# A change to a kernel

A Trainium2 kernel in Tile. Each change is traced through the code before it is run; then its result is given, and at the end why.

## The inputs

From the reference program:

~~~python
D_MODEL = 2048
BATCH = 1
SEQ = 512
DEPTH = 1
GRID_W = 64
MIX_DIM = D_MODEL
CONV_DIM = MIX_DIM // 2
NA_HEADS = 16
NA_HEAD_DIM = 64
NA_DIM = NA_HEADS * NA_HEAD_DIM
CONV_K = 31
WIN_H = 8
WIN_W = 16
IN_COLS = 2 * CONV_DIM + 3 * NA_DIM
D_FF = 5632
FFN_K = 3
EPS = 1e-6
kernel_name = "hybrid_conformer_conv_natten_convffn"
_drawn_inputs = setup_inputs
def setup_inputs(seed: int = 0) -> dict:
    key = jax.random.key(seed)
    ks = jax.random.split(key, 18)
    L = DEPTH
    def nrm(k, shape, scale):
        return jax.random.normal(k, shape, jnp.float32) * scale
    return {
        "x": nrm(ks[0], (BATCH, SEQ, D_MODEL), 1.0),
        "attn_norm_g": 1.0 + nrm(ks[1], (L, D_MODEL), 0.02),
        "w_in": nrm(ks[2], (L, D_MODEL, IN_COLS), D_MODEL ** -0.5),
        "conv_dw_w": nrm(ks[3], (L, CONV_K, CONV_DIM), CONV_K ** -0.5),
        "conv_dw_b": nrm(ks[4], (L, CONV_DIM), 0.02),
        "conv_ln_g": 1.0 + nrm(ks[5], (L, CONV_DIM), 0.02),
        "conv_ln_b": nrm(ks[6], (L, CONV_DIM), 0.02),
        "rpb": nrm(ks[7], (L, NA_HEADS, 2 * WIN_H - 1, 2 * WIN_W - 1), 0.1),
        "conv_out_g": 1.0 + nrm(ks[8], (L, CONV_DIM), 0.02),
        "na_out_g": 1.0 + nrm(ks[9], (L, NA_DIM), 0.02),
        "w_out": nrm(ks[10], (L, MIX_DIM, D_MODEL), MIX_DIM ** -0.5),
        "ffn_norm_g": 1.0 + nrm(ks[11], (L, D_MODEL), 0.02),
        "w_up": nrm(ks[12], (L, D_MODEL, 2 * D_FF), D_MODEL ** -0.5),
        "ffn_dw_w": nrm(ks[13], (L, FFN_K, 2 * D_FF), FFN_K ** -0.5),
        "ffn_dw_b": nrm(ks[14], (L, 2 * D_FF), 0.02),
        "w_down": nrm(ks[15], (L, D_FF, D_MODEL), D_FF ** -0.5),
        "final_norm_g": 1.0 + nrm(ks[16], (D_MODEL,), 0.02),
    }
def setup_inputs(seed=0):
    import zlib
    import numpy as np
    out = dict(_drawn_inputs(seed))
    spreads = {}
    factors = {'conv_dw_b': 2.711,
     'conv_ln_g': 4.234,
     'conv_ln_b': 4.912,
     'conv_out_g': 5.575,
     'na_out_g': 5.259,
     'ffn_norm_g': 5.03,
     'ffn_dw_b': 5.051,
     'final_norm_g': 2.902}
    for name, (base, spread) in spreads.items():
        noise = np.random.default_rng([zlib.crc32(name.encode()), seed]).standard_normal(out[name].shape)
        drawn = base * np.exp(spread * noise) if base else spread * noise
        out[name] = __import__('jax').numpy.asarray(drawn.astype(out[name].dtype))
    for name, factor in factors.items():
        out[name] = (out[name] * factor).astype(out[name].dtype)
    return out
~~~

## The kernel

This version passes the check below.

~~~python
from contextlib import ExitStack, contextmanager
import numpy as np
import concourse.bass as bass
import concourse.tile as tile
from concourse import mybir
from concourse.masks import make_identity
from concourse._compat import with_exitstack
F32 = mybir.dt.float32
F32R = mybir.dt.float32r
AF = mybir.ActivationFunctionType
ALU = mybir.AluOpType
AX = mybir.AxisListType
P = 128
D = 2048
S = 512
GW = 64
CONV = 1024
HEADS = 16
DH = 64
NA = 1024
CK = 31
WH = 8
WW = 16
FF = 5632
EPS = 1e-6
KD = D // P
NC_ = CONV // P
NP_ = HEADS // 2
NF = FF // P
U = 8
PAD = CK // 2
KW = 32
BLK = 16
NB = GW // BLK
KC0 = [0, 8, 24, 32]
H = S // 2
CH = 4
NCH = NF // CH
NT = 79
NR = 7
AHEAD = 3
STAT_AT = 1
IDLE = 9
NW = 4
NEG = -1.0e30
ORDER = "aaqaqaqaaqaqaqqq"
NORM_AT = 5
RA_AFTER = 5
PCOLS = [("g1", KD), ("dww", NC_ * CK), ("dwb", NC_), ("lng", NC_), ("lnb", NC_), ("cog", NC_),
         ("nag", NC_), ("g2", KD), ("fww", 2 * NF * 3), ("fwb", 2 * NF), ("g3", KD)]
POFF = {}
_o = 0
for _n, _w in PCOLS:
    POFF[_n] = _o
    _o += _w
NPAR = _o
@with_exitstack
def layer(ctx: ExitStack, tc: tile.TileContext, xT, w_in, w_out, w_up, w_down, par, tab, out):
    nc = tc.nc
    consts = ctx.enter_context(tc.tile_pool(name="consts", bufs=1))
    wpool = ctx.enter_context(tc.tile_pool(name="w", bufs=3))
    tp = ctx.enter_context(tc.tile_pool(name="t", bufs=NT))
    sm = ctx.enter_context(tc.tile_pool(name="sm", bufs=2))
    dram = ctx.enter_context(tc.tile_pool(name="dram", bufs=1, space=bass.MemoryType.DRAM))
    psm = ctx.enter_context(tc.tile_pool(name="psm", bufs=3, space=bass.MemoryType.PSUM))
    psa = ctx.enter_context(tc.tile_pool(name="psa", bufs=1, space=bass.MemoryType.PSUM))
    @contextmanager
    def shifted(by):
        at = tc.cur_priority
        tc.cur_priority = max(at + by, 0)
        yield
        tc.cur_priority = at + (tc.cur_priority - max(at + by, 0))
    def t2(name, dt=F32):
        return tp.tile([P, S], dt, tag="t2k", name=name)
    def t4(shape, name):
        return wpool.tile(shape, F32, tag="raw", name=name, bufs=NR)
    pin = tc.keep_in_program_order
    g1 = consts.tile([P, KD], F32, name="g1")
    pin(nc.scalar.dma_start(g1, par[:, POFF["g1"]:POFF["g1"] + KD]))
    prm = consts.tile([P, NPAR], F32, name="prm")
    def pc(name, i):
        o = POFF[name] + i
        return prm[:, o:o + 1]
    ones = consts.tile([P, P], F32, name="ones")
    nc.vector.memset(ones, 1.0)
    ident = consts.tile([P, P], F32, name="ident")
    make_identity(nc, ident)
    def raw_unit(src, n):
        raw = t4([P, U * P], "raw")
        return raw, nc.sync.dma_start(raw[:, :n], src)
    def parts(raw, n):
        hi = wpool.tile([P, U * P], F32R, tag="whi", name="whi", bufs=NW)
        lo = wpool.tile([P, U * P], F32R, tag="wlo", name="wlo", bufs=NW)
        i = nc.scalar.activation(hi[:, :n], raw[:, :n], AF.Copy)
        j = nc.vector.tensor_sub(lo[:, :n], raw[:, :n], hi[:, :n].bitcast(F32))
        return hi, lo, i, j
    def unit(src, n):
        return parts(raw_unit(src, n)[0], n)[:2]
    def mm3(ps, w, wk, mh, ml, start, stop):
        hi, lo = w[:2]
        a = slice(wk * P, (wk + 1) * P)
        nc.tensor.matmul(ps, hi[:, a], mh, start=start, stop=False)
        nc.tensor.matmul(ps, hi[:, a], ml, start=False, stop=False)
        return nc.tensor.matmul(ps, lo[:, a], mh, start=False, stop=stop)
    steps, asteps = [], []
    def tick(behind):
        for todo in (steps, asteps):
            while todo:
                try:
                    with tc.issue_after(behind.ins):
                        next(todo[0])
                    break
                except StopIteration:
                    todo.pop(0)
    plan, made = [], []
    def weights():
        at = weights.at
        weights.at += 1
        while len(made) < min(at + 1 + AHEAD, len(plan)):
            made.append(plan[len(made)]())
        return made[at]
    weights.at = 0
    def split(src, g, name):
        h, l = t2(name + "h", F32R), t2(name + "l", F32R)
        nc.scalar.activation(h, src, AF.Copy, scale=g)
        nc.vector.scalar_tensor_tensor(l, src, g, h.bitcast(F32), op0=ALU.mult, op1=ALU.subtract)
        return h, l
    def sum_sq(acc, src, first, to=slice(0, S)):
        if first:
            nc.scalar.activation(acc, src, AF.Square)
        else:
            q = t2("sq")[:, to]
            nc.scalar.activation(q, src, AF.Square)
            nc.vector.tensor_add(acc, acc, q)
    def rsqrt_steps(accs, n, name, to=slice(0, S), keep=True):
        if not isinstance(accs, tuple):
            accs = accs,
        m = (to.stop - to.start) // P
        ps = psa.tile([P, 2, S], F32, tag="sc", name="st")[:, 0]
        for i in range(m):
            for acc in accs:
                nc.tensor.matmul(ps[:, i:i + 1], acc[:, to.start + i * P:to.start + (i + 1) * P], ones[:, 0:1],
                                 start=acc is accs[0], stop=acc is accs[-1])
        v, r, y = (sm.tile([P, S // P], F32, tag="rs" + c, name="rs" + c)[:, :m] for c in "vry")
        nc.vector.tensor_scalar(v, ps[:, :m], 1.0 / n, EPS, op0=ALU.mult, op1=ALU.add)
        nc.scalar.activation(r, v, AF.Sqrt)
        nc.vector.reciprocal(r, r)
        nc.vector.scalar_tensor_tensor(y, r, -0.5, r, op0=ALU.mult, op1=ALU.mult)
        nc.vector.tensor_mul(y, y, v)
        nc.vector.scalar_tensor_tensor(y, y, 1.5, r, op0=ALU.add, op1=ALU.mult)
        dg = t2("dg")
        for i in range(m):
            nc.vector.tensor_scalar(dg[:, i * P:(i + 1) * P], ident, y[:, i:i + 1], None, op0=ALU.mult)
        yield
        ps = psa.tile([P, 2, S], F32, tag="sc", name="st")[:, 0]
        nc.tensor.matmul(ps[:, :m * P], ones, dg[:, :m * P], start=True, stop=True)
        if not keep:
            return ps[:, :m * P]
        res = t2(name)
        nc.scalar.activation(res[:, to], ps[:, :m * P], AF.Copy)
        return res
    def rsqrt_value(g):
        while True:
            try:
                next(g)
            except StopIteration as e:
                return e.value
    xs, x1 = [], []
    acc1 = t2("acc1")
    early = [[], []]
    def piece(u, j, c0, c1):
        if c0 == 0:
            early[j].append((t4([P, U * P], "raw"), wpool.tile([P, U * P], F32R, tag="whi", name="whi", bufs=NW),
                             wpool.tile([P, U * P], F32R, tag="wlo", name="wlo", bufs=NW)))
        n = (NC_, 0)[j]
        raw, hi, lo = (t[:, c0 * P:c1 * P] for t in early[j][u])
        pin(nc.sync.dma_start(raw, w_in[n, :, (u * U + c0) * P:(u * U + c1) * P]))
        pin(nc.scalar.activation(hi, raw, AF.Copy))
        pin(nc.vector.tensor_sub(lo, raw, hi.bitcast(F32)))
    idle = consts.tile([P, 1], F32, name="idle")
    pin(nc.scalar.activation(idle, ones[:, 0:1], AF.Square))
    ps = psa.tile([P, S], F32, tag="po", name="idle")
    for _ in range(IDLE):
        pin(nc.tensor.matmul(ps[:, :P], ones, ones, start=True, stop=True))
    pieces = {k: [(u, j, c0, c1) for j in range(2)]
              for k, u, c0, c1 in ((0, 0, 0, 2), (2, 0, 2, 4), (4, 0, 4, 8), (6, 1, 0, 4), (9, 1, 4, 8))}
    for k in range(KD):
        x1.append(t2("x"))
        last = pin(nc.sync.dma_start(x1[k], xT[k]))
        h, l = t2("xh", F32R), t2("xl", F32R)
        pin(nc.scalar.activation(h, x1[k], AF.Copy, scale=g1[:, k:k + 1]))
        pin(nc.vector.scalar_tensor_tensor(l, x1[k], g1[:, k:k + 1], h.bitcast(F32), op0=ALU.mult, op1=ALU.subtract))
        xs.append((h, l))
        for c in pieces.get(k, ()):
            piece(*c)
    with tc.issue_after(last.ins):
        nc.sync.dma_start(prm, par)
    a_, q_ = iter(range(NC_)), iter(range(NP_))
    for step in ORDER:
        i = next(a_ if step == "a" else q_)
        for n in ((NC_ + i, i) if step == "a" else (2 * NC_ + j * NP_ + i for j in range(3))):
            for u in range(KD // U):
                plan.append(lambda n=n, u=u: unit(w_in[n, :, u * U * P:(u + 1) * U * P], U * P))
    del plan[:4]
    for half in range(2):
        for d in range(KD):
            plan.append(lambda half=half, d=d: unit(w_out[half, d], U * P))
    rstd, late = [], []
    def stats1():
        for k in range(KD):
            sum_sq(acc1, x1[k], k == 0)
            if k % 4 == 3:
                yield
        for _ in range(STAT_AT):
            yield
        rstd.append((yield from rsqrt_steps(acc1, D, "rstd1")))
    steps.append(stats1())
    def project(n):
        ps = psm.tile([P, S], F32, tag="mm", name="pj")
        for u in range(KD // U):
            w = weights()
            for k in range(U):
                kk = u * U + k
                m = mm3(ps, w, k, xs[kk][0], xs[kk][1], kk == 0, kk == KD - 1)
            tick(m)
            while late and rstd:
                late.pop(0)()
        return ps
    def project_first():
        while len(made) < AHEAD:
            made.append(plan[len(made)]())
        both = [psa.tile([P, S], F32, tag="tr", name="pj", bufs=2) for _ in range(2)]
        for kk in range(KD):
            for j in range(2):
                m = mm3(both[j], early[j][kk // U][1:], kk % U, xs[kk][0], xs[kk][1], kk == 0, kk == KD - 1)
            if kk % 4 == 3:
                tick(m)
        return both
    ys, ypair = [], []
    def glu(i):
        pg, pv = project_first() if i == 0 else (project(NC_ + i), project(i))
        late.append(lambda: gated(i, pg, pv))
    def gated(i, pg, pv):
        g = t2("gate")
        nc.vector.tensor_mul(g, pg, rstd[0])
        nc.scalar.activation(g, g, AF.Sigmoid)
        nc.vector.tensor_mul(g, g, rstd[0])
        h = t2("ch")
        nc.vector.tensor_mul(h, pv, g)
        with shifted(600):
            if i % 2 == 0:
                ypair.append(t4([P, 2, S], "y"))
            y = ypair[-1][:, i % 2]
            o = POFF["dww"] + i * CK
            nc.vector.tensor_scalar(y, h, prm[:, o + PAD:o + PAD + 1], pc("dwb", i), op0=ALU.mult, op1=ALU.add)
            for j in range(CK):
                if j != PAD:
                    a, b = max(PAD - j, 0), S + min(PAD - j, 0)
                    nc.vector.scalar_tensor_tensor(y[:, a:b], h[:, a + j - PAD:b + j - PAD], prm[:, o + j:o + j + 1],
                                                   y[:, a:b], op0=ALU.mult, op1=ALU.add)
            ys.append(y)
    ma, ra = [], []
    def group_a():
        yield
        yield
        acc = t2("acc")
        nc.vector.tensor_add(acc, ys[0], ys[1])
        for i in range(2, NC_):
            nc.vector.tensor_add(acc, acc, ys[i])
        yield
        ps = psa.tile([P, 2, S], F32, tag="sc", name="st")[:, 0]
        nc.tensor.matmul(ps, ones, acc, start=True, stop=True)
        mu = t2("mu")
        nc.vector.tensor_scalar(mu, ps, 1.0 / CONV, None, op0=ALU.mult)
        acc = t2("acc")
        for i in range(NC_):
            nc.vector.tensor_sub(ys[i], ys[i], mu)
            sum_sq(acc, ys[i], i == 0)
        yield
        yield
        r = yield from rsqrt_steps(acc, CONV, "rln")
        acc = t2("acc")
        for i in range(NC_):
            nc.vector.tensor_mul(ys[i], ys[i], r)
            nc.scalar.activation(ys[i], ys[i], AF.Silu, scale=pc("lng", i), bias=pc("lnb", i))
            ma.append(split(ys[i], pc("cog", i), "ma"))
        for i in range(NC_):
            sum_sq(acc, ys[i], i == 0)
        for _ in range(RA_AFTER):
            yield
        ra.append((yield from rsqrt_steps(acc, CONV, "ra")))
    aos = []
    acc_na = t2("accna")
    def grid(t, c0, w):
        return t.rearrange("p (r c) -> p r c", c=GW)[:, :, c0:c0 + w]
    def qkv(p):
        got = []
        for j, nm in enumerate("qkv"):
            ps = project(2 * NC_ + j * NP_ + p)
            if nm == "q":
                t = t2(nm)
                by = "p (r b c) -> p r b c"
                nc.vector.tensor_mul(t.rearrange("p (b r c) -> p r b c", b=NB, r=WH),
                                     ps.rearrange(by, b=NB, r=WH), rstd[0].rearrange(by, b=NB, r=WH))
            elif nm == "k":
                t = t2(nm)
                nc.vector.tensor_mul(t, ps, rstd[0])
            else:
                t = [t2("vw").rearrange("p (b k) -> p b k", b=2) for _ in range(NB // 2)]
                for b in range(NB):
                    nc.vector.tensor_mul(t[b // 2][:, b % 2].rearrange("p (r c) -> p r c", c=KW), grid(ps, KC0[b], KW),
                                         grid(rstd[0], KC0[b], KW))
            got.append(t)
        return got
    def attend(p, q, k, v):
        hps = [slice(j * DH, (j + 1) * DH) for j in range(2)]
        vt = []
        for half in range(2):
            ps = psa.tile([P, 4, P], F32, tag="tr", name="trv", bufs=2)
            for c in range(4):
                nc.tensor.transpose(ps[:, c, :], v[half][:, c // 2, c % 2 * P:(c % 2 + 1) * P], ident)
            t = t2("vt").rearrange("p (c k) -> p c k", c=4)
            nc.scalar.activation(t, ps, AF.Copy)
            vt.append(t)
        po = psa.tile([P, S], F32, tag="po", name="po")
        soft = []
        def scores(b0):
            both = psa.tile([P, 2, 2, 2 * P], F32, tag="sc", name="sc")
            for i in range(2):
                b = b0 + i
                for j, hp in enumerate(hps):
                    m = nc.tensor.matmul(both[:, j, i, :], q[hp, b * P:(b + 1) * P], grid(k, KC0[b], KW)[hp],
                                         start=True, stop=True)
                    if i or j:
                        pin(m)
            for j in range(2):
                tb = t2("tab").rearrange("p (i k) -> p i k", i=2)
                i = nc.sync.dma_start(tb, tab[2 * p + j][:, b0 // 2:b0 // 2 + 2])
                if p == 0:
                    pin(i)
                s = t2("s").rearrange("p (i k) -> p i k", i=2)
                nc.vector.scalar_tensor_tensor(s, both[:, j], DH ** -0.5, tb, op0=ALU.mult, op1=ALU.add)
                nm = sm.tile([P, 2], F32, tag="nm", name="nm")
                nc.vector.tensor_reduce(nm, s, axis=AX.X, op=ALU.max, negate=True)
                su = sm.tile([P, 2], F32, tag="su", name="su")
                for i in range(2):
                    nc.scalar.activation(s[:, i], s[:, i], AF.Exp, bias=nm[:, i:i + 1], accum_out=su[:, i:i + 1])
                nc.vector.reciprocal(su, su)
                for i in range(2):
                    nc.scalar.activation(s[:, i], s[:, i], AF.Copy, scale=su[:, i:i + 1])
                soft.append(s)
        pts = []
        def turn():
            pts.clear()
            for j in range(2):
                s = soft.pop(0)
                ps = psa.tile([P, 4, P], F32, tag="tr", name="trp", bufs=2)
                for i in range(2):
                    for ch in range(2):
                        m = nc.tensor.transpose(ps[:, 2 * i + ch, :], s[:, i, ch * P:(ch + 1) * P], ident)
                        if i or j or ch:
                            pin(m)
                pt = t2("pt").rearrange("p (c k) -> p c k", c=4)
                nc.scalar.activation(pt, ps, AF.Copy)
                pts.append(pt)
        def values(b0):
            for i in range(2):
                b = b0 + i
                for ch in range(2):
                    for j in (1, 0):
                        hp = hps[j]
                        m = nc.tensor.matmul(grid(po, b * BLK, BLK)[hp], vt[b // 2][:, 2 * (b % 2) + ch, hp],
                                             pts[j][:, 2 * i + ch, :], start=(ch == 0), stop=(ch == 1))
                        if (i, ch, j) != (0, 0, 1):
                            pin(m)
        yield
        scores(0)
        yield
        yield
        if p < NORM_AT:
            turn()
            yield
            values(0)
            scores(2)
            yield
        else:
            scores(2)
            turn()
            yield
            values(0)
        yield
        turn()
        yield
        values(2)
        ao = t2("ao")
        nc.scalar.activation(ao, po, AF.Copy)
        aos.append(ao)
        sum_sq(acc_na, ao, p == 0)
        yield
    p, n = -1, 0
    for step in ORDER:
        if step == "a":
            if n < 2:
                with tc.issue_after(last.ins):
                    glu(n)
            else:
                glu(n)
            n += 1
            continue
        p += 1
        steps.append(attend(p, *qkv(p)))
        if p == NORM_AT:
            asteps.append(group_a())
    x2 = []
    for d in range(KD):
        xk = t2("x2")
        nc.sync.dma_start(xk, xT[d])
        x2.append(xk)
    def out_half(m, read):
        for d in range(KD):
            w = weights()
            ps = psm.tile([P, S], F32, tag="mm", name="po2")
            for k in range(U):
                i = mm3(ps, w, k, m[k][0], m[k][1], k == 0, k == U - 1)
            tick(i)
            read(d, ps)
    mb, wait = [], []
    def norm_b():
        r = yield from rsqrt_steps(acc_na, NA, "rna")
        for i in range(NP_):
            nc.vector.tensor_mul(aos[i], aos[i], r)
            mb.append(split(aos[i], pc("nag", i), "mb"))
            if i % 2:
                yield
    def read_a(d, ps):
        wait.append((d, ps))
        while ra and wait:
            d, ps = wait.pop(0)
            t = t2("oa")
            nc.vector.tensor_mul(t, ps, ra[0])
            nc.vector.tensor_add(x2[d], x2[d], t)
    steps.append(norm_b())
    assert len(ma) == NC_
    out_half(ma, read_a)
    assert not steps and not asteps and not wait
    sq2 = [dram.tile([P, S], F32, name=f"sq2{i}") for i in range(2)]
    xd = [dram.tile([P, S], F32, name=f"x2d{d}") for d in range(KD)]
    comb = [[] for _ in range(7)]
    def halves(src, c):
        t = t2("xc", F32R)
        nc.scalar.activation(t[:, :H], src, AF.Copy)
        nc.vector.tensor_sub(t[:, H:], src, t[:, :H].bitcast(F32))
        comb[c].append(t)
    def after(d, ps):
        nc.vector.tensor_add(x2[d], x2[d], ps)
        nc.sync.dma_start(xd[d], x2[d])
        q = t2("sq")
        nc.scalar.activation(q, x2[d], AF.Square)
        if d < 2:
            nc.gpsimd.dma_start(sq2[d], q)
        else:
            nc.gpsimd.dma_start(sq2[d % 2], q, accum_op=ALU.add)
        if d % 2 == 0:
            return
        b = []
        for i in (d - 1, d):
            t = t2("b")
            nc.scalar.activation(t, x2[i], AF.Copy, scale=pc("g2", i))
            b += [t[:, :H], t[:, H:]]
        b11, b12, b21, b22 = b
        t = t2("t")
        t1, t2_ = t[:, :H], t[:, H:]
        nc.vector.tensor_sub(t1, b11, b12)
        nc.vector.scalar_tensor_tensor(t2_, b22, -1.0, t1, op0=ALU.mult, op1=ALU.subtract)
        t = t2("t")
        t3, t4_ = t[:, :H], t[:, H:]
        nc.vector.tensor_sub(t3, b22, b12)
        nc.vector.scalar_tensor_tensor(t4_, t2_, -1.0, b21, op0=ALU.mult, op1=ALU.subtract)
        for c, f in enumerate((t4_, t1, t3, b11, t2_, b21, b22)):
            halves(f, c)
    rstd2 = []
    fwn = consts.tile([P, 3 * NF], F32, name="fwn")
    with tc.issue_after(last.ins):
        nc.vector.tensor_scalar(fwn, prm[:, POFF["fww"] + 3 * NF:POFF["fww"] + 6 * NF], -1.0, None, op0=ALU.mult)
    def stats2():
        acc2, q = t2("acc2"), t2("sq")
        nc.sync.dma_start(acc2, sq2[0])
        nc.sync.dma_start(q, sq2[1])
        yield
        nc.vector.tensor_add(acc2, acc2, q)
        rstd2.append((yield from rsqrt_steps(acc2, D, "rstd2")))
    def factors(f):
        def load(q):
            a[q] = raw_unit(w_up[f, q], U * P)[0]
            return a[q]
        def make(c):
            if c == 0:
                return load(A22)
            if c == 1:
                a["s"] = t4([P, U * P], "ws")
                add(a["s"], load(A21), a[A22])
            elif c == 2:
                add(a[A21], a[A21], load(A11))
                return a[A21]
            elif c == 3:
                return a[A11]
            elif c == 4:
                add(a["s"], a["s"], a[A11])
            elif c == 5:
                return load(A12)
            else:
                add(a["s"], a["s"], a[A12])
            return a["s"]
        a = {}
        return [lambda c=c: parts(make(c), U * P)[:2] for c in range(7)]
    A11, A21, A22, A12 = range(4)
    add = nc.vector.tensor_add
    def down_units(c, i, at):
        n = U // CH
        if not c:
            return ()
        if c < NCH - 1:
            return {3: (4 * i,), 6: (4 * i + n,)}.get(at, ())
        return {(1, 3): (0,), (1, 6): (2,), (2, 3): (4,), (2, 6): (6,), (3, 6): range(8, KD, n)}.get((i, at), ())
    def down_weights(f0, d0):
        return w_down[:, (f0 * KD + d0 * CH) * P:(f0 * KD + d0 * CH + U) * P]
    for c in range(NCH):
        for i in range(CH):
            for at, make in enumerate(factors(c * CH + i)):
                plan.append(make)
                for d0 in down_units(c, i, at):
                    plan.append(lambda c=c, d0=d0: unit(down_weights((c - 1) * CH, d0), U * P))
    out_half(mb, after)
    steps.append(stats2())
    def up(f, between):
        def product(c):
            w = weights()
            ps = (psa.tile([P, S], F32, tag="po", name="pu") if c == 6 else
                  psm.tile([P, S], F32, tag="mm", name="pu"))
            for k in range(U):
                hi, lo = (w[i][:, k * P:(k + 1) * P] for i in range(2))
                m = comb[c][k]
                wide = lambda: nc.tensor.matmul(ps, hi, m, start=k == 0, stop=k == U - 1)
                low = lambda: nc.tensor.matmul(ps[:, H:], lo, m[:, :H], start=False, stop=False)
                if k < U - 1:
                    wide()
                    i = low()
                else:
                    low()
                    i = wide()
            tick(i)
            between(c)
            return ps[:, :H], ps[:, H:]
        def copy(to, ps):
            nc.scalar.activation(to, ps, AF.Copy)
        def pair(name):
            return t2(name).rearrange("p (i t) -> p i t", i=2)
        def both(x):
            return x.unsqueeze(1).broadcast_to([P, 2, H])
        vv, low = pair("vv"), pair("pl")
        for i in range(2):
            m, l = product(i)
            copy(vv[:, i], m)
            copy(low[:, i], l)
        m7, l = product(2)
        add(vv, vv, low)
        low = pair("pl")
        copy(low[:, 0], l)
        m1, l = product(3)
        copy(low[:, 1], l)
        uu, v = pair("uu"), pair("vl")
        u, u2 = uu[:, 0], uu[:, 1]
        add(u2, m7, low[:, 0])
        add(v, vv, both(u2))
        m6, l = product(4)
        add(u, m1, low[:, 1])
        low = pair("pl")
        copy(low[:, 0], l)
        add(u2, u, m6)
        m2, l = product(5)
        add(u2, u2, low[:, 0])
        add(v, v, both(u2))
        add(vv[:, 1], vv[:, 1], u2)
        low, g = pair("pl"), pair("g")
        copy(low[:, 0], l)
        add(g[:, 0], u, m2)
        m3, l = product(6)
        copy(low[:, 1], l)
        add(g[:, 1], vv[:, 1], m3)
        add(g, g, low)
        g, v = (t.rearrange("p i t -> p (i t)") for t in (g, v))
        return g, v
    def up_apart(f, between):
        def product(c):
            w = weights()
            ps = (psa.tile([P, S], F32, tag="po", name="pu") if c == 6 else
                  psm.tile([P, S], F32, tag="mm", name="pu"))[:, :H]
            for k in range(U):
                m = comb[c][k]
                i = mm3(ps, w, k, m[:, :H], m[:, H:], k == 0, k == U - 1)
            tick(i)
            between(c)
            return ps
        vv, v, uu, g = (t2(n).rearrange("p (i t) -> p i t", i=2) for n in ("vv", "vl", "uu", "g"))
        both = lambda x: x.unsqueeze(1).broadcast_to([P, 2, H])
        for i in range(2):
            nc.scalar.activation(vv[:, i], product(i), AF.Copy)
        u, u2 = uu[:, 0], uu[:, 1]
        add(v, vv, both(product(2)))
        nc.scalar.activation(u, product(3), AF.Copy)
        add(u2, u, product(4))
        add(v, v, both(u2))
        add(vv[:, 1], vv[:, 1], u2)
        add(g[:, 0], u, product(5))
        add(g[:, 1], vv[:, 1], product(6))
        return tuple(t.rearrange("p i t -> p (i t)") for t in (g, v))
    def conv3(a, n):
        y = t2("uy")
        o = POFF["fww"] + 3 * n
        w, o = (prm, o) if n < NF else (fwn, o - POFF["fww"] - 3 * NF)
        nc.scalar.activation(y, a, AF.Identity, scale=w[:, o + 1:o + 2], bias=pc("fwb", n))
        nc.vector.scalar_tensor_tensor(y[:, 1:], a[:, :S - 1], w[:, o:o + 1], y[:, 1:], op0=ALU.mult, op1=ALU.add)
        nc.vector.scalar_tensor_tensor(y[:, :S - 1], a[:, 1:], w[:, o + 2:o + 3], y[:, :S - 1],
                                       op0=ALU.mult, op1=ALU.add)
        return y
    def hidden(f, between):
        g, v = (up_apart if f < CH else up)(f, between)
        nc.vector.tensor_mul(g, g, rstd2[0])
        nc.vector.tensor_mul(v, v, rstd2[0])
        g, v = conv3(g, f), conv3(v, NF + f)
        nc.scalar.activation(g, g, AF.Silu)
        nc.vector.tensor_mul(g, g, v)
        return g
    def in_two(g):
        h, l = t2("hh", F32R), t2("hl", F32R)
        nc.scalar.activation(h, g, AF.Copy)
        nc.vector.tensor_sub(l, g, h.bitcast(F32))
        return h, l
    def down(hs, ds, wide=False):
        for d0 in ds:
            w = weights()
            for d in range(d0, d0 + U // CH):
                ps = (psm.tile([P, S], F32, tag="mm", name="pd") if wide and d % 5 > 1 else
                      psa.tile([P, S], F32, tag="tr", name="pd", bufs=2))
                for k in range(CH):
                    mm3(ps, w, (d - d0) * CH + k, *hs[k], k == 0, k == CH - 1)
                t = t2("pdc")
                nc.scalar.activation(t, ps, AF.Copy)
                nc.gpsimd.dma_start(xd[d], t, accum_op=ALU.add)
    pend = None
    for c in range(NCH):
        hs = []
        for i in range(CH):
            last = c == NCH - 1 and i == CH - 1
            hs.append(hidden(c * CH + i, lambda at: None if last else down(pend, down_units(c, i, at))))
        hs = [in_two(h) for h in hs]
        if not last:
            pend = hs
    n = CH
    x2, ws = [], []
    def reload(d):
        x2.append(t2("x2"))
        nc.sync.dma_start(x2[d], xd[d])
    def last_weights(d0):
        raw, _ = raw_unit(down_weights(NF - CH, d0), U * P)
        for i in range(2):
            h, l = t2("dh", F32R), t2("dl", F32R)
            o = slice(i * n * P, (i + 1) * n * P)
            nc.scalar.activation(h, raw[:, o], AF.Copy)
            nc.vector.tensor_sub(l, raw[:, o], h.bitcast(F32))
            ws.append((h, l))
    for d in range(KD // 2):
        reload(d)
    for d in down_units(NCH - 1, CH - 1, 6):
        down(pend, (d,), wide=True)
        last_weights(len(ws))
        last_weights(len(ws))
    for d in range(KD // 2, KD):
        reload(d)
    def finish(d, r, to, apart=False):
        o = t2("fin").rearrange("p (i t) -> p i t", i=2)
        for i in range(2):
            x, g = x2[d + i][:, to], pc("g3", d + i)
            if apart:
                nc.scalar.activation(x, x, AF.Copy, scale=g)
                nc.gpsimd.tensor_mul(o[:, i], x, r)
            else:
                nc.vector.scalar_tensor_tensor(o[:, i], x, g, r, op0=ALU.mult, op1=ALU.mult)
        nc.sync.dma_start(out[d:d + 2, :, to].rearrange("d p t -> p d t"), o)
    def half(to, between):
        acc = t2("acc3")
        for d in range(KD):
            ps = psm.tile([P, S], F32, tag="mm", name="pd")[:, to]
            for k in range(n):
                mm3(ps, ws[d], k, hs[k][0][:, to], hs[k][1][:, to], k == 0, k == n - 1)
            nc.vector.tensor_add(x2[d][:, to], x2[d][:, to], ps)
            if d < KD - 1:
                sum_sq(acc[:, to], x2[d][:, to], d == 0, to=to)
            else:
                q = t2("sq")
                nc.scalar.activation(q[:, to], x2[d][:, to], AF.Square)
            between(d)
        return rsqrt_steps((acc, q), D, "rstd3", to=to, keep=False)
    h0, h1 = slice(0, H), slice(H, S)
    stats, todo = half(h0, lambda d: None), list(range(0, KD, 2))
    r0 = []
    def first_half(d):
        if d == 0:
            next(stats)
        elif d == 2:
            try:
                next(stats)
            except StopIteration as e:
                r0.append(e.value)
        elif d > 2 and d % 5 != 4 and todo:
            finish(todo.pop(0), r0[0], h0)
    r = rsqrt_value(half(h1, first_half))
    assert not todo
    rb = t2("rb")[:, h1]
    nc.scalar.activation(rb, r, AF.Copy)
    for d in range(0, KD, 2):
        apart = d in (2, 8)
        finish(d, rb if apart else r, h1, apart)
def _cols(a):
    return np.asarray(a).reshape(-1, P).T
def _units(w):
    k, n = w.shape
    return w.reshape(k // P, P, n // P, P).transpose(2, 1, 0, 3).reshape(n // P, P, k)
def kernel(**inputs):
    import concourse.bacc as bacc
    from concourse.bass_utils import run_bass_kernel_spmd
    a = {n: np.asarray(v) for n, v in inputs.items()}
    xT = np.ascontiguousarray(a["x"][0].T).reshape(KD, P, S)
    w_in = np.ascontiguousarray(_units(a["w_in"][0]))
    wo = a["w_out"][0]
    w_out = np.stack([_units(wo[:CONV]), _units(wo[CONV:])])
    w_up = _units(a["w_up"][0])
    wd = a["w_down"][0]
    w_down = np.concatenate([_units(wd[f * P:(f + CH) * P]).transpose(1, 0, 2).reshape(P, -1)
                             for f in range(0, NF, CH)], axis=1)
    wu = w_up.reshape(2, NF, P, KD // 2, 2, P).transpose(1, 0, 4, 2, 3, 5).reshape(NF, 4, P, U * P)
    w_up = np.ascontiguousarray(wu[:, [0, 2, 3, 1]])
    par = np.concatenate([
        _cols(a["attn_norm_g"][0]),
        a["conv_dw_w"][0].T.reshape(NC_, P, CK).transpose(1, 0, 2).reshape(P, -1),
        _cols(a["conv_dw_b"][0]), _cols(a["conv_ln_g"][0]), _cols(a["conv_ln_b"][0]),
        _cols(a["conv_out_g"][0]), _cols(a["na_out_g"][0]), _cols(a["ffn_norm_g"][0]),
        a["ffn_dw_w"][0].T.reshape(2 * NF, P, 3).transpose(1, 0, 2).reshape(P, -1),
        _cols(a["ffn_dw_b"][0]), _cols(a["final_norm_g"])], axis=1)
    rpb = a["rpb"][0]
    qr, qc = np.divmod(np.arange(P), BLK)
    kr, kc = np.divmod(np.arange(2 * P), KW)
    tab = np.full((HEADS, 3, P, 2 * P), NEG, rpb.dtype)
    for kind, b in ((0, 0), (1, 1), (2, 3)):
        c = b * BLK + qc[:, None]
        k = KC0[b] + kc[None, :]
        start = np.clip(c - WW // 2, 0, GW - WW)
        q_, k_ = np.nonzero((k >= start) & (k < start + WW))
        tab[:, kind, q_, k_] = rpb[:, kr[k_] - qr[q_] + WH - 1, (k - c)[q_, k_] + WW - 1]
    tab = np.ascontiguousarray(tab.transpose(0, 2, 1, 3))
    arrays = {"xT": xT, "w_in": w_in, "w_out": w_out, "w_up": w_up, "w_down": w_down,
              "par": np.ascontiguousarray(par), "tab": tab}
    nc = bacc.Bacc("TRN2", target_bir_lowering=False, num_devices=1, dynamic_dma_scratch_size=1024)
    args = [nc.dram_tensor(f"in_{n}", v.shape, mybir.dt.from_np(v.dtype), kind="ExternalInput").ap()
            for n, v in arrays.items()]
    out = nc.dram_tensor("out_T", (KD, P, S), F32, kind="ExternalOutput").ap()
    with tile.TileContext(nc) as tc:
        layer(tc, *args, out)
    r = run_bass_kernel_spmd(nc, [{f"in_{n}": v for n, v in arrays.items()}], core_ids=[0])
    return np.asarray(r.results[0]["out_T"]).reshape(D, S).T[None]
~~~

## The check

Each version is built for the chip and then run in the instruction-level simulator with its race detector on. The run must end, and the outputs must be finite and agree with the reference within bounds. A version can fail by a data race, a semaphore race, a deadlock, NaN or inf, wrong values, a read of memory that it has not written, or a refusal by the build. The simulator fills memory that was never written with NaN and refuses most reads of bytes that still belong to an earlier tile. Tile gives a tile its slot at its first write; tiles of one tag take their slots in the order in which the code first writes them, while other ready work may be reordered; a deadlock over slots is found when the kernel is built. The race detector takes semaphore waits and drains, with what follows from them, as order. Queue order serves between TensorE's matmuls and transposes, except in the row-tile case below; on another engine it does not order a compute instruction's write after an earlier compute instruction's read, whatever the distance. It also counts as data races, when nothing orders them, two engines on one PSUM bank and 32-partition quadrant, reads included; two matmuls from different row tiles of one tiling mode into one bank and quadrant; and two Pool instructions in which different Q7 cores both read or both write the same 16 partitions, the cores being counted from each operand's start partition. A wait on an engine's compute instruction covers its earlier compute instructions. Most reads of SBUF or PSUM bytes last written under another tensor's name are refused, padding included.

## Change 1, to the kernel above

~~~diff
--- before.py
+++ after.py
@@ -43,8 +43,8 @@
 IDLE = 9
 NW = 4
 NEG = -1.0e30
-ORDER = "aaqaqaqaaqaqaqqq"
-NORM_AT = 5
+ORDER = "vaaqavaqaaqaqaqqqq"
+NORM_AT = 4
 RA_AFTER = 5
 PCOLS = [("g1", KD), ("dww", NC_ * CK), ("dwb", NC_), ("lng", NC_), ("lnb", NC_), ("cog", NC_),
          ("nag", NC_), ("g2", KD), ("fww", 2 * NF * 3), ("fwb", 2 * NF), ("g3", KD)]
@@ -55,7 +55,7 @@
     _o += _w
 NPAR = _o
 @with_exitstack
-def layer(ctx: ExitStack, tc: tile.TileContext, xT, w_in, w_out, w_up, w_down, par, tab, out):
+def layer(ctx: ExitStack, tc: tile.TileContext, xT, w_in, w_v, w_out, w_up, w_down, par, tab, out):
     nc = tc.nc
     consts = ctx.enter_context(tc.tile_pool(name="consts", bufs=1))
     wpool = ctx.enter_context(tc.tile_pool(name="w", bufs=3))
@@ -132,11 +132,13 @@
             q = t2("sq")[:, to]
             nc.scalar.activation(q, src, AF.Square)
             nc.vector.tensor_add(acc, acc, q)
-    def rsqrt_steps(accs, n, name, to=slice(0, S), keep=True):
+    def rsqrt_steps(accs, n, name, to=slice(0, S), keep=True, col=None):
         if not isinstance(accs, tuple):
             accs = accs,
         m = (to.stop - to.start) // P
-        ps = psa.tile([P, 2, S], F32, tag="sc", name="st")[:, 0]
+        bank = lambda: (psa.tile([P, 2, S], F32, tag="sc", name="st")[:, 0] if col is None else
+                        psa.tile([P, S], F32, tag="po", name="st"))
+        ps = bank()
         for i in range(m):
             for acc in accs:
                 nc.tensor.matmul(ps[:, i:i + 1], acc[:, to.start + i * P:to.start + (i + 1) * P], ones[:, 0:1],
@@ -148,11 +150,13 @@
         nc.vector.scalar_tensor_tensor(y, r, -0.5, r, op0=ALU.mult, op1=ALU.mult)
         nc.vector.tensor_mul(y, y, v)
         nc.vector.scalar_tensor_tensor(y, y, 1.5, r, op0=ALU.add, op1=ALU.mult)
+        if col is not None:
+            nc.vector.tensor_copy(col, y)
         dg = t2("dg")
         for i in range(m):
             nc.vector.tensor_scalar(dg[:, i * P:(i + 1) * P], ident, y[:, i:i + 1], None, op0=ALU.mult)
         yield
-        ps = psa.tile([P, 2, S], F32, tag="sc", name="st")[:, 0]
+        ps = bank()
         nc.tensor.matmul(ps[:, :m * P], ones, dg[:, :m * P], start=True, stop=True)
         if not keep:
             return ps[:, :m * P]
@@ -165,16 +169,14 @@
                 next(g)
             except StopIteration as e:
                 return e.value
-    xs, x1 = [], []
+    xs, x1, early = [], [], []
     acc1 = t2("acc1")
-    early = [[], []]
-    def piece(u, j, c0, c1):
-        if c0 == 0:
-            early[j].append((t4([P, U * P], "raw"), wpool.tile([P, U * P], F32R, tag="whi", name="whi", bufs=NW),
-                             wpool.tile([P, U * P], F32R, tag="wlo", name="wlo", bufs=NW)))
-        n = (NC_, 0)[j]
-        raw, hi, lo = (t[:, c0 * P:c1 * P] for t in early[j][u])
-        pin(nc.sync.dma_start(raw, w_in[n, :, (u * U + c0) * P:(u * U + c1) * P]))
+    def piece(k):
+        if k % 2 == 0:
+            early.append((t4([P, U * P], "raw"), wpool.tile([P, U * P], F32R, tag="whi", name="whi", bufs=NW),
+                          wpool.tile([P, U * P], F32R, tag="wlo", name="wlo", bufs=NW)))
+        raw, hi, lo = (t[:, k % 2 * S:(k % 2 + 1) * S] for t in early[-1])
+        pin(nc.sync.dma_start(raw, w_v[0, k // 2, :, k % 2 * S:(k % 2 + 1) * S]))
         pin(nc.scalar.activation(hi, raw, AF.Copy))
         pin(nc.vector.tensor_sub(lo, raw, hi.bitcast(F32)))
     idle = consts.tile([P, 1], F32, name="idle")
@@ -182,8 +184,40 @@
     ps = psa.tile([P, S], F32, tag="po", name="idle")
     for _ in range(IDLE):
         pin(nc.tensor.matmul(ps[:, :P], ones, ones, start=True, stop=True))
-    pieces = {k: [(u, j, c0, c1) for j in range(2)]
-              for k, u, c0, c1 in ((0, 0, 0, 2), (2, 0, 2, 4), (4, 0, 4, 8), (6, 1, 0, 4), (9, 1, 4, 8))}
+    rcol = consts.tile([P, S // P], F32, name="rcol")
+    rstd, late = [], []
+    def stats1():
+        for k in range(KD):
+            sum_sq(acc1, x1[k], k == 0)
+            if k % 2:
+                yield
+        rstd.append((yield from rsqrt_steps(acc1, D, "rstd1", col=rcol)))
+    steps.append(stats1())
+    def value_sums(ps, w, kk, c):
+        a = slice(c * S, (c + 1) * S)
+        for i in range(S // P):
+            xh, xl = (x[:, i * P:(i + 1) * P] for x in xs[kk])
+            nc.tensor.matmul(ps[i], xh, w[0][:, a], start=kk == 0, stop=False)
+            nc.tensor.matmul(ps[i], xh, w[1][:, a], start=False, stop=False)
+            m = nc.tensor.matmul(ps[i], xl, w[0][:, a], start=False, stop=kk == KD - 1)
+        return m
+    vts = []
+    def value_tiles(ps):
+        vd = dram.tile([S, S], F32, name=f"vd{len(vts)}")
+        for i in range(S // P):
+            t = t2("v")
+            nc.scalar.activation(t, ps[i], AF.Copy, scale=rcol[:, i:i + 1])
+            nc.sync.dma_start(vd[i * P:(i + 1) * P], t)
+        by = vd.rearrange("(r c) d -> r c d", c=GW)
+        vt = []
+        for b in range(NB):
+            for ch in range(2):
+                vt.append(t2("vt"))
+                for r in range(4):
+                    nc.sync.dma_start(vt[-1][r * KW:(r + 1) * KW], by[4 * ch + r, KC0[b]:KC0[b] + KW])
+        vts.append(vt)
+    both = psa.tile([P, 2, S], F32, tag="sc", name="pv")
+    vps = [both[:, 0], both[:, 1]] + [psa.tile([P, S], F32, tag="tr", name="pv", bufs=2) for _ in range(2)]
     for k in range(KD):
         x1.append(t2("x"))
         last = pin(nc.sync.dma_start(x1[k], xT[k]))
@@ -191,30 +225,26 @@
         pin(nc.scalar.activation(h, x1[k], AF.Copy, scale=g1[:, k:k + 1]))
         pin(nc.vector.scalar_tensor_tensor(l, x1[k], g1[:, k:k + 1], h.bitcast(F32), op0=ALU.mult, op1=ALU.subtract))
         xs.append((h, l))
-        for c in pieces.get(k, ()):
-            piece(*c)
+        piece(k)
+        m = value_sums(vps, early[-1][1:], k, k % 2)
+        if k % 2:
+            tick(m)
+    late.append(lambda: value_tiles(vps))
     with tc.issue_after(last.ins):
         nc.sync.dma_start(prm, par)
     a_, q_ = iter(range(NC_)), iter(range(NP_))
-    for step in ORDER:
+    for step in ORDER[1:]:
+        if step == "v":
+            for u in range(KD // 2):
+                plan.append(lambda u=u: unit(w_v[1, u], U * P))
+            continue
         i = next(a_ if step == "a" else q_)
-        for n in ((NC_ + i, i) if step == "a" else (2 * NC_ + j * NP_ + i for j in range(3))):
+        for n in ((NC_ + i, i) if step == "a" else (2 * NC_ + j * NP_ + i for j in range(2))):
             for u in range(KD // U):
                 plan.append(lambda n=n, u=u: unit(w_in[n, :, u * U * P:(u + 1) * U * P], U * P))
-    del plan[:4]
     for half in range(2):
         for d in range(KD):
             plan.append(lambda half=half, d=d: unit(w_out[half, d], U * P))
-    rstd, late = [], []
-    def stats1():
-        for k in range(KD):
-            sum_sq(acc1, x1[k], k == 0)
-            if k % 4 == 3:
-                yield
-        for _ in range(STAT_AT):
-            yield
-        rstd.append((yield from rsqrt_steps(acc1, D, "rstd1")))
-    steps.append(stats1())
     def project(n):
         ps = psm.tile([P, S], F32, tag="mm", name="pj")
         for u in range(KD // U):
@@ -226,19 +256,19 @@
             while late and rstd:
                 late.pop(0)()
         return ps
-    def project_first():
-        while len(made) < AHEAD:
-            made.append(plan[len(made)]())
-        both = [psa.tile([P, S], F32, tag="tr", name="pj", bufs=2) for _ in range(2)]
-        for kk in range(KD):
-            for j in range(2):
-                m = mm3(both[j], early[j][kk // U][1:], kk % U, xs[kk][0], xs[kk][1], kk == 0, kk == KD - 1)
-            if kk % 4 == 3:
-                tick(m)
-        return both
+    def project_values():
+        while late:
+            late.pop(0)()
+        ps = ([psa.tile([P, S], F32, tag="tr", name="pv", bufs=2)] +
+              [psm.tile([P, S], F32, tag="mm", name="pv") for _ in range(3)])
+        for u in range(KD // 2):
+            w = weights()
+            for c in range(2):
+                value_sums(ps, w, 2 * u + c, c)
+        value_tiles(ps)
     ys, ypair = [], []
     def glu(i):
-        pg, pv = project_first() if i == 0 else (project(NC_ + i), project(i))
+        pg, pv = project(NC_ + i), project(i)
         late.append(lambda: gated(i, pg, pv))
     def gated(i, pg, pv):
         g = t2("gate")
@@ -295,33 +325,22 @@
         return t.rearrange("p (r c) -> p r c", c=GW)[:, :, c0:c0 + w]
     def qkv(p):
         got = []
-        for j, nm in enumerate("qkv"):
+        for j, nm in enumerate("qk"):
             ps = project(2 * NC_ + j * NP_ + p)
             if nm == "q":
                 t = t2(nm)
                 by = "p (r b c) -> p r b c"
                 nc.vector.tensor_mul(t.rearrange("p (b r c) -> p r b c", b=NB, r=WH),
                                      ps.rearrange(by, b=NB, r=WH), rstd[0].rearrange(by, b=NB, r=WH))
-            elif nm == "k":
+            else:
                 t = t2(nm)
                 nc.vector.tensor_mul(t, ps, rstd[0])
-            else:
-                t = [t2("vw").rearrange("p (b k) -> p b k", b=2) for _ in range(NB // 2)]
-                for b in range(NB):
-                    nc.vector.tensor_mul(t[b // 2][:, b % 2].rearrange("p (r c) -> p r c", c=KW), grid(ps, KC0[b], KW),
-                                         grid(rstd[0], KC0[b], KW))
             got.append(t)
         return got
-    def attend(p, q, k, v):
+    def attend(p, q, k):
         hps = [slice(j * DH, (j + 1) * DH) for j in range(2)]
-        vt = []
-        for half in range(2):
-            ps = psa.tile([P, 4, P], F32, tag="tr", name="trv", bufs=2)
-            for c in range(4):
-                nc.tensor.transpose(ps[:, c, :], v[half][:, c // 2, c % 2 * P:(c % 2 + 1) * P], ident)
-            t = t2("vt").rearrange("p (c k) -> p c k", c=4)
-            nc.scalar.activation(t, ps, AF.Copy)
-            vt.append(t)
+        vt = vts[p * 2 // NP_]
+        cols = [slice(p % (NP_ // 2) * P + j * DH, p % (NP_ // 2) * P + (j + 1) * DH) for j in range(2)]
         po = psa.tile([P, S], F32, tag="po", name="po")
         soft = []
         def scores(b0):
@@ -369,11 +388,10 @@
                 for ch in range(2):
                     for j in (1, 0):
                         hp = hps[j]
-                        m = nc.tensor.matmul(grid(po, b * BLK, BLK)[hp], vt[b // 2][:, 2 * (b % 2) + ch, hp],
+                        m = nc.tensor.matmul(grid(po, b * BLK, BLK)[hp], vt[2 * b + ch][:, cols[j]],
                                              pts[j][:, 2 * i + ch, :], start=(ch == 0), stop=(ch == 1))
                         if (i, ch, j) != (0, 0, 1):
                             pin(m)
-        yield
         scores(0)
         yield
         yield
@@ -396,9 +414,11 @@
         nc.scalar.activation(ao, po, AF.Copy)
         aos.append(ao)
         sum_sq(acc_na, ao, p == 0)
-        yield
     p, n = -1, 0
-    for step in ORDER:
+    for step in ORDER[1:]:
+        if step == "v":
+            project_values()
+            continue
         if step == "a":
             if n < 2:
                 with tc.issue_after(last.ins):
@@ -731,7 +751,9 @@
     from concourse.bass_utils import run_bass_kernel_spmd
     a = {n: np.asarray(v) for n, v in inputs.items()}
     xT = np.ascontiguousarray(a["x"][0].T).reshape(KD, P, S)
-    w_in = np.ascontiguousarray(_units(a["w_in"][0]))
+    w_in = np.ascontiguousarray(_units(a["w_in"][0][:, :2 * CONV + 2 * NA]))
+    wv = a["w_in"][0][:, 2 * CONV + 2 * NA:].reshape(KD // 2, 2, P, 2, S)
+    w_v = np.ascontiguousarray(wv.transpose(3, 0, 2, 1, 4).reshape(2, KD // 2, P, 2 * S))
     wo = a["w_out"][0]
     w_out = np.stack([_units(wo[:CONV]), _units(wo[CONV:])])
     w_up = _units(a["w_up"][0])
@@ -758,7 +780,7 @@
         q_, k_ = np.nonzero((k >= start) & (k < start + WW))
         tab[:, kind, q_, k_] = rpb[:, kr[k_] - qr[q_] + WH - 1, (k - c)[q_, k_] + WW - 1]
     tab = np.ascontiguousarray(tab.transpose(0, 2, 1, 3))
-    arrays = {"xT": xT, "w_in": w_in, "w_out": w_out, "w_up": w_up, "w_down": w_down,
+    arrays = {"xT": xT, "w_in": w_in, "w_v": w_v, "w_out": w_out, "w_up": w_up, "w_down": w_down,
               "par": np.ascontiguousarray(par), "tab": tab}
     nc = bacc.Bacc("TRN2", target_bir_lowering=False, num_devices=1, dynamic_dma_scratch_size=1024)
     args = [nc.dram_tensor(f"in_{n}", v.shape, mybir.dt.from_np(v.dtype), kind="ExternalInput").ap()
~~~

### Trace

1. The hunks, in order.
- `ORDER` gains two "v" steps and holds 8 "a" and 8 "q". `NORM_AT` becomes 4.
- `layer` takes `w_v`.
- `rsqrt_steps` gains `col`; with it the statistics use PSUM tag "po" and `y` is copied to `col`.
- `piece(k)` loads 512-column halves of `w_v[0]` into tags "raw", "whi", "wlo".
- New: `rcol`, `value_sums`, `value_tiles` (DRAM `vd`, "t2k" tiles "v" and "vt"), `vps` on "sc" and both "tr" slots. `stats1` moves up.
- The `k` loop calls `piece`, `value_sums` and `tick`; `value_tiles(vps)` joins `late`.
- The plan gains 8 `w_v[1]` units and loses the v projections.
- `project_values` replaces `project_first` (one "tr", three "mm").
- `qkv` and `attend` drop v, its transposes and two yields.
- The host builds `w_v`.

2. Layout. `wv` is [u, c, p, half, col] and becomes [half, u, p, c·512+col], so row (2u+c)·128+p meets `xs[2u+c]`. `ps[i]` is [128 tokens, 512 columns], one bank. `rcol[:, i]` is `y[:, i]`, the statistic of token i·128+p. `vt[2b+ch]` row r·32+kc is grid row 4ch+r, column `KC0[b]`+kc, matching key index ch·128+r·32+kc. For p=5, `vts[1]` with columns 128.. gives channel 640 = 5·128. The indices agree.

3. First loop. `early` makes 8 units on 4 "whi" slots. Unit 4, written at k=8, needs unit 0 released; its readers are the matmuls of k=0,1, which need only earlier writes. Ticks fall at k=1,3,…,15; the tick at k=1 squares `x1[0]`, `x1[1]`, the last `x1[14]`, `x1[15]`, all loaded already. `stats1` stands at its 8th yield.

4. Ticks after the loop, two per `project`. Glu 0: T1 runs the first part of `rsqrt_steps` ("po", after `idle`, which has no reader beyond its matmuls) and writes `rcol`. T2 ends it and fills `rstd`; `late` then traces `value_tiles(vps)`, after `rcol` is written. Had the statistics used "sc" they would have needed `both`, which `rcol` frees; `bank()` on "po" removes that cycle. Glu 0 ends at T4 with "mm" tiles 1, 2. Glu 1: tile 3 takes the third slot, T5 runs `gated(0)`, tile 4 reuses slot 1. q0 (T9–T12) runs `gated(1)` at T9.

5. `attend` yields. For p<4: segment 1 `scores(0)`, 2 empty, 3 `turn`, 4 `values(0)`+`scores(2)`, 5 empty, 6 `turn`, 7 `values(2)` and the `ao` copy, then `StopIteration`, so the next generator starts on that same tick. For p≥4: `scores(0)`, empty, `scores(2)`+`turn`, `values(0)`, `turn`, `values(2)`: 6 segments.

6. The second "v". After q0 comes "a" (glu 2, T13–T16): segments 1–4 of `attend(0)`. `project_values` has no tick. It first runs `gated(2)`, which frees both "mm" tiles. Does its "tr" tile wait on something later? "tr" order: `vps[2]`, `vps[3]`, two `trp` of segment 3, then `pv`. It needs the first `trp`, read by the `pt` copy traced at T15. Segment 6's `trp` tiles follow: the first takes the other slot, the second waits for `pv`, freed by the copy in `value_tiles`, already traced. The open `po` is a separate bank. No PSUM cycle arises here.

7. Later ticks. Glu 3 T17–20: `attend(0)` ends at T19. q1 T21–24; a4 T25–28; a5 T29–32: `attend(1)` runs T25–T31. q2 T33–36; a6 T37–40; q3 T41–44: `attend(2)` T37–T43. a7 T45–48; q4 T49–52: `attend(3)` T45–T51, and `gated(7)` runs at T49, so `ys` is full. q5 T53–56, q6 T57–60, q7 T61–64: `attend(4)` T53–58, `attend(5)` T58–63, `attend(6)` T63–68, `attend(7)` T68–73.

8. `group_a` starts at T53. T53, T54 are yields; T55 sums; T56 the mean; T57 empty; T58 and T59 run `rsqrt_steps`, and T59 fills `ma`. `assert len(ma) == NC_` at T64 holds. Five yields cover T59–T63; T64 starts `ra`, T65 finishes it, before `read_a(0)`. `norm_b` starts at T73: T74–T77 yield at i=1,3,5,7, T78 ends. `out_half` ticks T65–T80, so the second assert holds. "sc" sharing: every `scores` tile is read within its segment and, in these steps, every "st" tile before its yield.

9. "t2k" slots, 79. The budget is unchanged while lifetimes move, so it is counted.
- Near T2: `xs` 32, `x1` up to 16, `acc1`, `dg`, `rstd`, then 4 "v" and 8 "vt": about 63, and `x1` is already dying. (`acc_na` takes its slot at its first write.)
- At `project_values`: `xs` 32, `rstd` 1, `vts` 16, "v" up to 4, `q`,`k` 2, `s`/`pt`/`tab` up to 6, `gate`/`ch` 2–4: about 65.
- At T59, the peak: `xs` 32, `rstd` 1, `vts[1]` 8 (`vts[0]` died at T51), `aos` 5, `acc_na` 1, q/k of p=5 and q of p=6 3, `s` 2, `ma` 16, `r`, `acc`, `sq` 3: 71. At T62–64: `aos` 6, q/k of p=6,7 4, `s`/`pt`/`tab` up to 6, `acc`/`dg` 2, with 32+1+8+1+16: about 76. It fits narrowly.
- The 16 `x2` loads are traced after T64. In written order they need slots from `xs`, which die with the q7 projections, traced earlier. Then 16 `x2` replace 33 tiles.

10. "raw" slots, 7. `ypair` holds up to 4 until T59, leaving 3 for loads, each freed by `parts`. The prefetch of 1+`AHEAD` = 4 units matches `NW`=4; in `project_values`, unit n+4 is made only after unit n's matmuls are traced. Plan order follows `ORDER[1:]`: 4 units per "a" and "q", 8 per "v", as consumed.

11. New operands. `value_sums` uses F32R slices of `xs` as stationary, [128,128], with F32R moving of 512; each `ps[i]` is its own bank, `start` on its first matmul only. The two banks of `both` hold one group each, so no `start` clears another's bits. The ScalarE copy reads PSUM with an SBUF pointer scale. In `values`, the stationary is now a [128,64] F32 slice of a "t2k" tile, K=128, output at partition 0 or 64, same shape as before.

12. The DRAM round trip. Four DMAs write `vd` rows 0–511 whole; 32 DMAs read 32-row windows, the last rows 7·64+32..511, in bounds. Each "vt" tile is written on partitions 0–31, 32–63, 64–95, 96–127, all 512 columns, so no unwritten byte is read. The Trainium skill, "DMA: Bandwidth & Descriptors", says one queue does not order a DMA after the one whose data it reads; here `vd` is a pool tile, so Tile tracks the read and emits the wait. The four writes into one "vt" are disjoint. `vd0` and `vd1` have separate names.

13. SBUF growth is `rcol`, 16 bytes padded; `dram` tiles cost none. The passing total is "raw" 28 KiB, "whi"/"wlo" 32 KiB, "t2k" 158 KiB = 223232 bytes, plus `ones`, `ident` 1024, `prm` 704·4 = 2816, `fwn` 528, `g1` 64, `idle`, `sm` a few hundred, and 1024 scratch: about 229000 of 229376. With 32-byte padding: `fwn` 544, `idle` 32, `sm` 5 tags·2·32 = 320, giving 229056. `rcol` adds 32: 229088, under the limit by 288 bytes. PSUM: 3+2+2+1 = 8 banks, unchanged.

14. Weighing. No fault certain on every schedule was found. The possible ones are a slot deadlock on "t2k" (76 of 79 by step 9) and the thin SBUF margin of step 13. The riskiest new access is the read of `vd` into "vt", closed by `vd = dram.tile(...)` being tracked; the `sc` cycle is closed by `bank()` on "po". The version is expected to pass, with a deadlock at build the likeliest alternative.

Verdict before the run: it passes the check (chance of passing: 70 in 100).

### Result

The version passed the check.

## Why change 1 passed

A near version deadlocked:

~~~text
DeadlockException: Deadlock detected!
Tile whi_4284 (needed by I-4286, InstActivation from kernel.py::94) is waiting for a slot of tag 'whi' (without tag= or offset=, a tile's tag is its name) of pool 'w' (bufs=4); all of that tag's slots are held by whi_4076, whi_4115, whi_4160, whi_4234.
Tile po2_4238 (needed by I-4239, InstMatmult from kernel.py::102) is waiting for a slot of tag 'mm' of pool 'psm' (bufs=3); all of that tag's slots are held by po2_4080, po2_4119, po2_4164.
[cut]
~~~

From that version to this one:

~~~diff
--- before.py
+++ after.py
@@ -44,6 +44,6 @@
 NW = 4
 NEG = -1.0e30
-ORDER = "vvaaqaqaqaaqaqaqqq"
-NORM_AT = 5
+ORDER = "vaaqavaqaaqaqaqqqq"
+NORM_AT = 4
 RA_AFTER = 5
 PCOLS = [("g1", KD), ("dww", NC_ * CK), ("dwb", NC_), ("lng", NC_), ("lnb", NC_), ("cog", NC_),
~~~

The tight place is `read_a`: `while ra and wait:` leaves each `po2` tile unread until `group_a` delivers `ra`, and `psm` has `bufs=3`. By the code, `ra` must be finished by the tick of d=2, because `tick` queues those matmuls behind the current tile's last matmul with `tc.issue_after(behind.ins)`.

`group_a` needs 13 ticks. In the earlier kernel a "q" step gave 6 ticks, so q6 and q7 gave 12 after `NORM_AT = 5`. With `enumerate("qk")` a "q" step gives 4. `NORM_AT = 4` with an `ORDER` ending in `qqqq` restores 12 ticks (q5 to q7), so `ra` ends on the tick of d=0. Placing the last "a" before q4 fills `ys` in time.

The near version kept `NORM_AT = 5`, which leaves 8 ticks. `ma` is filled at tick 7, so the assert holds, but ticks 12 and 13 fall behind d=3 and d=4. The message matches: po2_4238 waits for an "mm" slot held by po2_4080, po2_4119 and po2_4164, that is d=3 behind d=0 to 2, since `read_a` reads no `po2` tile before `ra` exists. Their readers need `ra`, whose matmuls queue behind that waiting tile. The wait of whi_4284 likely follows, since the four prefetched units have no matmul that can run. The message is cut before the rest of the cycle. Such a build gives no program. The diff also moves the second "v": in the near version `project_values` runs first and its `while late:` traces `value_tiles(vps)` before `rcol` is written, a separate fault by the code that the printed message does not report.

On a chip. No chip run of this version is shown, and a pass in the simulator leaves that open.

The trace in hindsight. Step 8 decided it: "T65 finishes it, before `read_a(0)`" is the count that keeps "mm" from filling. The trace did not say that a later `ra` deadlocks, and step 14 named "t2k", the SBUF margin and `vd` as the risks and left it out.

Step 13 is false in "`prm` 704·4 = 2816": `NPAR` is 16+248+40+16+264+88+16 = 688, or 2752 bytes. Its total becomes 229024, and the margin is not "288 bytes". No message shown confirms the 32-byte padding used there. Step 9 is false in "At T59, the peak": its own count for T62–64, about 76, is above the 71 of T59.

The cycle over "sc" in step 4 is not run. The pass settles the two open doubts for this build: 79 "t2k" slots suffice and SBUF fits.

To carry over. When a change removes projections that drive `tick`, recount how many ticks each generator still gets, and check that a result which queued PSUM tiles wait for is traced before those tiles exceed their tag's `bufs`.
